# A change to a kernel

A Trainium2 kernel in Tile. Each change is traced through the code before it is run; then its result is given, and at the end why.

## The inputs

From the reference program:

~~~python
D_MODEL = 1024
BATCH = 1
SEQ = 1024
DEPTH = 1
PLE_DIM = 256
GRID_W = 64
H_DIFF = 4
DH_DIFF = 64
DV_DIFF = 2 * DH_DIFF
H_NA = 8
DH_NA = 64
WIN_R = 8
WIN_C = 16
N_BUCKETS = 32
MAX_DIST = 128
Q_BLOCK = 128
W_A = H_DIFF * DV_DIFF
W_B = H_NA * DH_NA
D_MIX = W_A + W_B
SPLITS = (
    2 * H_DIFF * DH_DIFF,
    2 * H_DIFF * DH_DIFF,
    W_A,
    W_A,
    W_B,
    W_B,
    W_B,
    W_B,
)
D_IN = sum(SPLITS)
EPS = 1e-6
NEG = -1e30
kernel_name = "hybrid_diffattn_natten_encoder_layer"
_first_inputs = setup_inputs
_narrow_inputs = setup_inputs
~~~

The reference program's inputs, by name, type and shape:

~~~text
x: float32 [1, 1024, 1024]
p: float32 [1, 1, 1024, 256]
norm_g: float32 [1, 1024]
w_in: float32 [1, 1024, 4096]
w_out: float32 [1, 1024, 1024]
q_norm_a: float32 [1, 64]
k_norm_a: float32 [1, 64]
lam_q1: float32 [1, 64]
lam_k1: float32 [1, 64]
lam_q2: float32 [1, 64]
lam_k2: float32 [1, 64]
subln_g: float32 [1, 128]
t5_bias: float32 [32, 4]
q_norm_b: float32 [1, 64]
k_norm_b: float32 [1, 64]
na_rpb: float32 [1, 8, 15, 31]
w_ple_gate: float32 [1, 1024, 1024]
w_ple_proj: float32 [1, 256, 1024]
~~~

## The kernel

This version passes the check below. Parts that the changes do not touch are left out, as marked.

~~~python
from contextlib import ExitStack
import concourse.bass as bass
import concourse.tile as tile
from concourse import mybir
from concourse._compat import with_exitstack
F32 = mybir.dt.float32
F32R = mybir.dt.float32r
I32 = mybir.dt.int32
AF = mybir.ActivationFunctionType
OP = mybir.AluOpType
DRAM = bass.MemoryType.DRAM
PSUM = bass.MemoryType.PSUM
P = 128
D = 1024
S = 1024
D_IN = 4096
EPS = 1e-6
LAM_INIT = 0.8 - 0.6 * 1.0
BIG = 3.0e38
NB2 = 11
COL = dict(qa=0, ka=512, va=1024, za=1536, qb=2048, kb=2560, vb=3072, zb=3584)
COL0 = (0, 8, 24, 40)
WID = (24, 32, 32, 24)
OSC = 2.0 ** -40
FMAX_SC = 2.0 ** 48 * (1.0 - 2.0 ** -24)
def ap_of(t, off, dims):
    return bass.AP(tensor=t.tensor, offset=t.offset + off, ap=[list(d) for d in dims])
def back(t, off, dims):
    return bass.AP(tensor=t.tensor, offset=t.offset + off, ap=[list(t.ap[0])] + [list(d) for d in dims])
@with_exitstack
def layer_kernel(ctx, tc, x, p, ngr, w_in, w_out, gains, lamv, t5p, rpbp, w_gate, w_ple,
                 onehot, pen, sel, out):
    nc = tc.nc
    sb = ctx.enter_context(tc.tile_pool(name="sb", bufs=1))
    psp = ctx.enter_context(tc.tile_pool(name="psp", bufs=1, space=PSUM))
    dr = ctx.enter_context(tc.tile_pool(name="dr", bufs=1, space=DRAM))
    ctx.enter_context(tc.manual_schedule())
    cnt = [0]
    def nm(s):
        cnt[0] += 1
        return f"{s}_{cnt[0]}"
    def T8(shape, dt=F32, n="t8"):
        return sb.tile(shape, dt, name=nm(n), tag="b8", bufs=16)
    def T4(shape, dt=F32, n="t4"):
        return sb.tile(shape, dt, name=nm(n), tag="b4", bufs=8)
    def TA(shape, dt=F32, n="ta"):
        return sb.tile(shape, dt, name=nm(n), tag="a4", bufs=6)
    def T2(shape, dt=F32, n="t2"):
        return sb.tile(shape, dt, name=nm(n), tag="b2", bufs=NB2)
    def T15(shape, dt=F32, n="t15"):
        return sb.tile(shape, dt, name=nm(n), tag="b2", bufs=NB2)
    def TS(shape, dt=F32, n="ts"):
        return sb.tile(shape, dt, name=nm(n), tag="sm", bufs=16)
    def T16(shape, dt=F32, n="t16"):
        return sb.tile(shape, dt, name=nm(n), tag="s16", bufs=5)
    def TN(shape, dt=F32, n="tn"):
        return sb.tile(shape, dt, name=nm(n), tag="nz", bufs=10)
    def CT(shape, dt=F32, n="c"):
        n = nm(n)
        return sb.tile(shape, dt, name=n, tag=n, bufs=1)
    def PS(shape, n="ps"):
        return psp.tile(shape, F32, name=nm(n), tag="ps", bufs=4)
    def PS2(shape, n="ps2"):
        return psp.tile(shape, F32, name=nm(n), tag="ps2", bufs=2)
    def DT(shape, dt=F32, n="d"):
        n = nm(n)
        return dr.tile(shape, dt, name=n, tag=n, bufs=1)
    def raw(a):
        return a.bitcast(F32) if a.dtype == F32R else a
    def ld(o, i):
        return nc.sync.dma_start(raw(o), raw(i))
    def st(o, i):
        return nc.sync.dma_start(raw(o), raw(i))
    def stp(o, i):
        return nc.gpsimd.dma_start(raw(o), raw(i))
    cast = nc.gpsimd.dma_start
    mm = nc.tensor.matmul
    act = nc.scalar.activation
    V = nc.vector
    G = nc.gpsimd
    pt_ = T8([P, 8, 256], n="p")
    wpr = T8([P, 2, D], n="wpr")
    wpv = w_ple.rearrange("(k q) d -> q k d", q=P)
    xts = {}
    def load_p(i):
        ld(pt_[:, 2 * i:2 * i + 2], p[i * 256:i * 256 + 256, :].rearrange("(t q) d -> q t d", q=P))
    def load_x(i):
        xt = T8([P, 2, D], n="x")
        for u in range(2):
            t = 2 * i + u
            ld(xt[:, u], x[t * P:(t + 1) * P, :])
            xts[t] = xt[:, u]
    load_p(0)
    for c in range(2):
        for k in range(2):
            ld(wpr[:, k, c * 512:c * 512 + 512], wpv[:, k, c * 512:c * 512 + 512])
    load_x(0)
    ngb = T4([P, D], n="ngb")
    ld(ngb, ap_of(ngr, 0, [[0, P], [1, D]]))
    gv = CT([P, 5], n="gv")
    ld(gv, gains)
    jp = T15([P, P], I32, "jp")
    G.iota(jp, pattern=[[1, P]], base=0, channel_multiplier=-1)
    idn = CT([P, P], n="idn")
    V.tensor_scalar(idn, jp, 0.0, None, op0=OP.is_equal)
    nhalf = CT([P, 16], n="nhalf")
    V.memset(nhalf, -0.5)
    ones = CT([P, 1], n="ones")
    V.memset(ones, 1.0)
    PAIRS = (("kb", "vb"), ("ka", "qa"), ("qb", "va"))
    SEQ = [(pi, "P2") for pi in range(3)]
    SEQ += [(pi, n) for pi in range(3) for n in ("P1", "P6", "P7", "P4", "P5", "P3")]
    LEFT = dict(P1="A11", P2="A12", P6="S2", P5="S1", P3="S4", P7="S3", P4="A22")
    RIGHT = dict(P1=((0, 0),), P2=((1, 0),), P6=((1, 1), (0, 1)), P7=(), P4=((1, 0),), P5=((1, 1),), P3=())
    chunks = [(pi, n, k) for pi, n in SEQ for k in range(4)]
    steps = [(pi, n, h) for pi, n in SEQ for h in range(2)]
    raws = {}
    wts = {}
    tk = {}
    def w_load(j):
        if j >= len(chunks):
            return
        pi, n, k = chunks[j]
        raws[j] = []
        for rh, ch in RIGHT[n]:
            r = T2([P, 512], n="wraw")
            c, r0 = COL[PAIRS[pi][ch]], rh * 512 + k * P
            ld(r, w_in[r0:r0 + P, c:c + 512])
            raws[j].append(r)
    def w_sum(j):
        if j >= len(chunks):
            return
        pi, n, k = chunks[j]
        if n == "P6":
            r, o = raws[j]
            G.tensor_tensor(r, r, o, op=OP.subtract)
            t = tk["b11", k]
            G.tensor_tensor(t, t, r, op=OP.add)
            tk["t3", k], tk["t2", k] = r, t
            raws[j] = t
        elif n == "P7":
            raws[j] = tk.pop(("t3", k))
        elif n == "P4":
            r = raws[j][0]
            G.tensor_tensor(r, r, tk["t2", k], op=OP.subtract)
            raws[j] = r
        elif n == "P5":
            r, t = raws[j][0], tk.pop(("t2", k))
            G.tensor_tensor(t, r, t, op=OP.subtract)
            tk["b22", k] = r
            raws[j] = t
        elif n == "P3":
            raws[j] = tk.pop(("b22", k))
        else:
            raws[j] = raws[j][0]
    def w_split(j):
        if j >= len(chunks):
            return
        pi, n, k = chunks[j]
        r = raws.pop(j)
        if n == "P1":
            tk["b11", k] = r
        w = T4([P, 2, 512], F32R, n="w")
        wts[chunks[j]] = w
        act(w[:, 0], r, AF.Copy)
        low = G if n in ("P1", "P3") and (pi, n) != (0, "P1") else V
        low.tensor_tensor(w[:, 1], r, w.bitcast(F32)[:, 0], op=OP.subtract)
    psb = {}
    def step_mm(i, k0, k1):
        pi, pr_, h = steps[i]
        new = pr_ in ("P2", "P1", "P5")
        if new and k0 == 0:
            psb[h] = PS2([P, 2, 512], "ips")
        cont = not new
        lh, ll = XA[LEFT[pr_]]
        for k in range(k0, k1):
            w = wts[pi, pr_, k]
            for u in range(2):
                a = (2 * h + u) * P
                ps = psb[h][:, u]
                mm(ps, lh[:, k, a:a + P], w[:, 0], start=(new and k == 0), stop=False, skip_group_check=cont)
                mm(ps, lh[:, k, a:a + P], w[:, 1], start=False, stop=False, skip_group_check=cont)
                mm(ps, ll[:, k, a:a + P], w[:, 0], start=False, stop=(k == 3), skip_group_check=cont)
    X, Y = {}, {}
    ud = [DT([P, 4, 512], n="ud") for _ in range(3)]
    c11 = {}
    def u_load(i):
        pi, n, h = steps[i]
        c11[h] = TA([P, 2, 512], n="C")
        ld(c11[h], ud[pi][:, 2 * h:2 * h + 2])
    def step_evac(i):
        pi, n, h = steps[i]
        ps = psb[h]
        hs = slice(2 * h, 2 * h + 2)
        if n in ("P6", "P7"):
            u, b = (X, "X") if n == "P6" else (Y, "Y")
            if h == 0:
                u[0] = T8([P, 4, 512], n=b)
            act(u[0][:, hs], ps, AF.Copy)
            return None
        if n == "P1":
            c = c11.pop(h)
            V.tensor_tensor(c, ps, c, op=OP.add)
            return PAIRS[pi][0], 2 * h, c
        c = TA([P, 2, 512], n="C")
        if n == "P2":
            act(c, ps, AF.Copy)
            pst.append(lambda: st(ud[pi][:, hs], c))
            return None
        if n == "P4":
            act(c, ps, AF.Copy)
            return PAIRS[pi][0], 4 + 2 * h, c
        V.tensor_tensor(c, ps, (Y if n == "P5" else X)[0][:, hs], op=OP.add)
        return PAIRS[pi][1], (4 if n == "P5" else 0) + 2 * h, c
    wph = T8([P, 2, D], F32R, n="wph")
    wpl = T8([P, 2, D], F32R, n="wpl")
    def split_ple(c):
        cs = slice(c * 512, c * 512 + 512)
        for k in range(2):
            act(wph[:, k, cs], wpr[:, k, cs], AF.Copy)
            (G if c else V).tensor_tensor(wpl[:, k, cs], wpr[:, k, cs], wph.bitcast(F32)[:, k, cs], op=OP.subtract)
    def warm(n):
        ps = PS([P, P], "warm")
        for i in range(n):
            mm(ps, idn, idn, start=True, stop=True)
# ... lines 226 to 229 left out
    def ple_t(t):
        tp = PS([P, 2, P], "tp")
        for k in range(2):
            nc.tensor.transpose(tp[:, k], pt_[:, t, k * P:(k + 1) * P], idn)
        h = T15([P, 2, P], F32R, "ph")
        l = T15([P, 2, P], F32R, "pl")
        act(h, tp, AF.Copy)
        V.tensor_tensor(l, tp, h.bitcast(F32), op=OP.subtract)
        phl[t] = (h, l)
    def ple_mm(t, c0=0, c1=2):
        h, l = phl[t]
        if c0 == 0:
            po[t] = TA([P, D], n="pp")
        o = po[t]
        for c in range(c0, c1):
            cs = slice(c * 512, c * 512 + 512)
            ps = PS([P, 512], "pps")
            for i, (a, w) in enumerate(((h, wph), (l, wph), (h, wpl))):
                for k in range(2):
                    mm(ps, a[:, k], w[:, k, cs], start=(i + k == 0), stop=(i + k == 3))
            if c == 0:
                act(o[:, cs], ps, AF.Copy, scale=0.5)
            else:
                V.tensor_scalar(o[:, cs], ps, 0.5, None, op0=OP.mult)
        if c1 == 2:
            pst.append(lambda: st(ppd[t], o))
    def ple_st():
        while pst:
            pst.pop(0)()
    XA = {}
    a21d = DT([P, 2, 4, 512], F32R, n="a21")
    def x_tiles(*names):
        for n in names:
            XA[n] = (T8([P, 4, 512], F32R, n="xh"), T8([P, 4, 512], F32R, n="xl"))
    def xq(kc, hf):
        return XA["A%d%d" % (hf + 1, kc // 4 + 1)]
    def xh(kc, a, b):
        return xq(kc, a // 512)[0][:, kc % 4, a % 512:a % 512 + b - a]
    def xl(kc, a, b):
        return xq(kc, a // 512)[1][:, kc % 4, a % 512:a % 512 + b - a]
    xhats = {}
    def x_norm(t):
        xt = xts.pop(t)
        ss = TS([P, 1], n="xss")
        hat = TA([P, D], n="xhat")
        act(hat, xt, AF.Square, accum_out=ss)
        ms = TS([P, 1], n="xms")
        V.tensor_scalar(ms, ss, 1.0 / D, EPS, op0=OP.mult, op1=OP.add)
        rs = TS([P, 1], n="xrs")
        G.tensor_tensor(rs, ms, nhalf[:, 0:1], op=OP.pow)
        V.scalar_tensor_tensor(hat, xt, rs, ngb, op0=OP.mult, op1=OP.mult)
        xhats[t] = hat
    def split(n, ts, src, low):
        h, l = XA[n]
        act(h[:, :, ts], src, AF.Copy)
        low.tensor_tensor(l[:, :, ts], src, h.bitcast(F32)[:, :, ts], op=OP.subtract)
    def x_trans(t):
        hat = xhats.pop(t)
        u = t % 4
        ts = slice(u * P, u * P + P)
        pt = [PS([P, 4, P], "xtp") for _ in range(2)]
        for b in range(2):
            for k in range(4):
                kc = 4 * b + k
                nc.tensor.transpose(pt[b][:, k], hat[:, kc * P:(kc + 1) * P], idn)
        if t < 4:
            split("A11", ts, pt[0], V)
            split("A12", ts, pt[1], V)
            return
        a21 = xsum[1][:, u]
        s1 = xsum[0][:, u]
        act(a21, pt[0], AF.Copy)
        sp = TA([P, 2, 4, P], F32R, n="a21s")
        act(sp[:, 0], pt[0], AF.Copy)
        V.tensor_tensor(s1, pt[1], a21, op=OP.add)
        split("A22", ts, pt[1], V)
        split("S1", ts, s1, V)
        V.tensor_tensor(sp[:, 1], a21, sp.bitcast(F32)[:, 0], op=OP.subtract)
        pst.append(lambda: st(a21d[:, :, :, ts], sp))
    xsum = []
    def xv(t):
        ts = slice((t % 4) * P, (t % 4) * P + P)
        return ts, xsum[0][:, t % 4], lambda n, i: XA[n][i].bitcast(F32)[:, :, ts]
    def x_sums1(t):
        ts, s, f = xv(t)
        a21 = xsum[1][:, t % 4]
        G.tensor_tensor(s, s, f("A11", 0), op=OP.subtract)
        G.tensor_tensor(s, s, f("A11", 1), op=OP.subtract)
        G.tensor_tensor(a21, f("A11", 0), a21, op=OP.subtract)
        G.tensor_tensor(a21, a21, f("A11", 1), op=OP.add)
    def x_splits(t):
        ts, s, f = xv(t)
        split("S2", ts, s, V)
        split("S3", ts, xsum[1][:, t % 4], V)
    def x_sums2(t):
        ts, s, f = xv(t)
        G.tensor_tensor(s, f("A12", 0), s, op=OP.subtract)
        G.tensor_tensor(s, s, f("A12", 1), op=OP.add)
    def x_split4(t):
        ts, s, f = xv(t)
        split("S4", ts, s, V)
    def x_reload():
        XA["A21"] = (T8([P, 4, 512], F32R, n="xh"), T8([P, 4, 512], F32R, n="xl"))
        for i in range(2):
            ld(XA["A21"][i], a21d[:, i])
    qkd = {n: (DT([4, P, S], F32R, n=n + "h"), DT([4, P, S], F32R, n=n + "l")) for n in ("qa", "ka", "qb", "kb")}
    vad = (DT([S, 512], F32R, n="vah"), DT([S, 512], F32R, n="val"))
    vbd = DT([S, 512], n="vb")
    gk = CT([P, 2], n="gk")
    g64 = lambda v: v.rearrange("p u (g d) -> p (u g) d", d=64)
    def qk_norm1(ps):
        ss = T16([P, 16], n="qss")
        for u in range(2):
            sq = PS([P, 512], "sq")
            act(sq, ps[:, u], AF.Square)
            V.tensor_reduce(ss[:, 8 * u:8 * u + 8], sq.rearrange("p (g d) -> p g d", d=64), op=OP.add,
                            axis=mybir.AxisListType.X)
        ms = T16([P, 16], n="qms")
        V.tensor_scalar(ms, ss, 1.0 / 64, EPS, op0=OP.mult, op1=OP.add)
        rs = T16([P, 16], n="qrs")
        G.tensor_tensor(rs, ms, nhalf, op=OP.pow)
        return ps, rs
    def qk_norm2(ps, rs):
        V.tensor_tensor(g64(ps), g64(ps), rs[:, :, None].to_broadcast([P, 16, 64]), op=OP.mult)
    def qk_trans(n, t0, qn, us=(0, 1)):
        if us[0] == 0:
            qst[0] = TA([P, 4, 256], F32R, "sth"), TA([P, 4, 256], F32R, "stl")
        sh, sl = qst[0]
        for u in us:
            tp = PS([P, 4, P], "qtp")
            for g in range(4):
                nc.tensor.transpose(tp[:, g], qn[:, u, g * P:(g + 1) * P], idn)
            if n == "qb":
                i0 = lambda r: tp.rearrange("p g (r j c) -> p g r j c", r=2, j=4)[:, :, r]
                sel_ = lambda s, r: s.rearrange("p g (j r c) -> p g j r c", j=4, r=4)[:, :, :, 2 * u + r]
                for r in range(2):
                    act(sel_(sh, r), i0(r), AF.Copy)
                for r in range(2):
                    V.tensor_tensor(sel_(sl, r), i0(r), sel_(sh.bitcast(F32), r), op=OP.subtract)
            else:
                cs = slice(u * P, u * P + P)
                if n[0] == "k":
                    sc = gk[:, 0:1] if n == "ka" else gk[:, 1:2]
                    act(sh[:, :, cs], tp, AF.Copy, scale=sc)
                    V.scalar_tensor_tensor(sl[:, :, cs], tp, sc, sh.bitcast(F32)[:, :, cs],
                                           op0=OP.mult, op1=OP.subtract)
                else:
                    act(sh[:, :, cs], tp, AF.Copy)
                    low = lambda cs=cs, tp=tp: V.tensor_tensor(sl[:, :, cs], tp, sh.bitcast(F32)[:, :, cs],
                                                               op=OP.subtract)
                    if len(us) == 1:
                        zl.append(low)
                    else:
                        low()
        if us[-1] == 1:
            pst.append(lambda: qk_store(n, t0, sh, sl))
    qst = {}
    def qk_store(n, t0, sh, sl):
        for s, d in zip((sh, sl), qkd[n]):
            if n == "qb":
                q4, r0 = t0 // 4, 4 * ((t0 // 2) % 2)
                for g in range(4):
                    st(ap_of(d, g * P * S + q4 * 512 + r0 * 16, [[S, P], [128, 4], [1, 64]]),
                       s[:, g].rearrange("p (j m) -> p j m", j=4))
            else:
                st(d[:, :, t0 * P:(t0 + 2) * P].rearrange("g p s -> p g s"), s)
    def v_evac(n, t0, c):
        if n == "vb":
            pst.append(lambda: st(vbd[t0 * P:(t0 + 2) * P, :].rearrange("(u q) d -> q u d", q=P), c))
        else:
            h = TA([P, 2, 512], F32R, "vah")
            act(h, c, AF.Copy)
            V.tensor_tensor(c, c, h.bitcast(F32), op=OP.subtract)
            for d, v in zip(vad, (h, c)):
                pst.append(lambda d=d, v=v: st(d[t0 * P:(t0 + 2) * P, :].rearrange("(u q) d -> q u d", q=P), v))
    t5z = []
    def t5_zero():
        t5z.append(T2([32, P], n="t5t"))
        V.memset(t5z[0], 0.0)
    def lam_loads():
        t5t = t5z[0]
        lv = T15([P, 4, 64], n="lv")
        ld(lv, ap_of(lamv, 0, [[0, P], [64, 4], [1, 64]]))
        ld(t5t[:, 0:4], t5p)
        selt = T2([32, 256], n="sel")
        ld(selt, sel)
        return lv, t5t, selt
    nlam = CT([P, 1], n="nlam")
    btd = DT([4, 2048], n="btd")
    def lam_and_t5():
        lv, t5t, selt = lam_in
        pr = T15([P, 2, 64], n="lpr")
        V.tensor_tensor(pr, lv[:, 0:4:2], lv[:, 1:4:2], op=OP.mult)
        dt_ = TS([P, 2], n="ldot")
        V.tensor_reduce(dt_, pr, op=OP.add, axis=mybir.AxisListType.X)
        V.tensor_scalar(dt_, dt_, 88.0, None, op0=OP.min)
        ex = TS([P, 2], n="lex")
        act(ex, dt_, AF.Exp)
        lm = TS([P, 1], n="lam")
        V.tensor_tensor(lm, ex[:, 0:1], ex[:, 1:2], op=OP.subtract)
        V.tensor_scalar(lm, lm, LAM_INIT, -1.0, op0=OP.add, op1=OP.mult)
        V.tensor_scalar(nlam, lm, 1e25, -1e25, op0=OP.min, op1=OP.max)
        bt = [T4([4, D], n="bt") for _ in range(2)]
        ps = PS([P, 512], "t5ps")
        mm(ps[:, 0:256], t5t, selt, start=True, stop=True)
        act(bt[0][:, 896:1024], ps[0:4, 0:128], AF.Copy)
        act(bt[1][:, 0:128], ps[0:4, 128:256], AF.Copy)
        V.tensor_copy(bt[0][:, 0:896], ps[0:4, 0:1].to_broadcast([4, 896]))
        V.tensor_copy(bt[1][:, 128:1024], ps[0:4, 255:256].to_broadcast([4, 896]))
        for g in range(2):
            st(btd[:, g * D:(g + 1) * D], bt[g])
    zraw = {}
    zw = {}
    def z_load(col):
        r = T4([P, 8, P], n="zraw")
        ld(r, w_in[:, col:col + P].rearrange("(k q) d -> q k d", q=P))
        zraw[col] = r
    def z_split(col, k0=0, k1=8):
        r = zraw[col]
        if k0 == 0:
            zw[col] = T8([P, 2, 8, P], F32R, n="zw")
        w = zw[col]
        act(w[:, 0, k0:k1], r[:, k0:k1], AF.Copy)
        def low():
            V.tensor_tensor(w[:, 1, k0:k1], r[:, k0:k1], w.bitcast(F32)[:, 0, k0:k1], op=OP.subtract)
        zl.append(low)
    zl = []
    zp = []
    def z_low():
        while zl:
            zl.pop(0)()
    def z_fin():
        while zp:
            zp.pop(0)()
    def z_mm(col, us):
        z_low()
        w = zw[col]
        for hf in range(2):
            a, b = hf * 512, hf * 512 + 512
            ps = PS([P, 512], "zps")
            for kc in range(8):
                mm(ps, w[:, 0, kc], xh(kc, a, b), start=(kc == 0), stop=False)
                mm(ps, w[:, 0, kc], xl(kc, a, b), start=False, stop=False)
                mm(ps, w[:, 1, kc], xh(kc, a, b), start=False, stop=(kc == 7))
                if kc < 7:
                    yield 3
            th = T2([P, 512], n="zth")
            act(th, ps, AF.Tanh, scale=0.5)
            def fin(th=th, ps=ps, hf=hf):
                V.scalar_tensor_tensor(th, th, 1.0, ps, op0=OP.add, op1=OP.mult)
                us[hf] = th
                if col < COL["qb"]:
                    st(uad[(col - COL["za"]) // P][:, hf * 512:hf * 512 + 512], th)
            zp.append(fin)
            yield 3
    uad = DT([4, P, S], n="uad")
    ybd = (DT([4, P, S], F32R, n="ybh"), DT([4, P, S], F32R, n="ybl"))
    kb = {}
    qb = {}
    Rt = {}
    Vw = {}
    def load_k(pr):
        k1 = T8([P, 2, S], F32R, n="K1")
        h, l = qkd["kb"]
        for (dst, s) in ((k1[0:64], h), (k1[64:128], l), (K2[pr % 2][0:64], h)):
            ld(dst, s[pr].rearrange("(h d) s -> d h s", h=2))
        kb[pr] = k1
    def load_q(pr, R):
        q1 = T4([P, 2, 512], F32R, n="Q1")
        h, l = qkd["qb"]
        for (dst, s) in ((q1[0:64], h), (q1[64:128], h), (Q2[R][0:64], l)):
            ld(dst, s[pr, :, R * 512:(R + 1) * 512].rearrange("(h d) s -> d h s", h=2))
        qb[pr, R] = q1
    def load_r(pr):
        r = []
        for h in range(2):
            t = TA([P, 752], n="R")
            ld(t, ap_of(rpbp, (2 * pr + h) * 23 * 48 + 1, [[48, 8], [1, 16], [1, 752]]))
            r.append(t)
        Rt[pr] = r
    def load_v(pr, R, j):
        w = WID[j]
        v = T15([P, 3, P], n="Vw")
        for m in range(3):
            r0 = 4 * R + 4 * m
            ld(v[0:4 * w, m], ap_of(vbd, (r0 * 64 + COL0[j]) * 512 + pr * P, [[64 * 512, 4], [512, w], [1, P]]))
        Vw[pr, R, j] = v
    na = {}
    def na_s(pr, R, j):
        w = WID[j]
        n = 12 * w
        r0 = 4 if R else 0
        pss = PS2([P, 2, 512], "nsp")
        for h in range(2):
            for i, (q, k) in enumerate(((qb[pr, R], kb[pr]), (Q2[R], K2[pr % 2]))):
                kv = k[:, h].rearrange("p (r c) -> p r c", c=64)[:, r0:r0 + 12, COL0[j]:COL0[j] + w]
                mm(pss[:, h, 0:n].rearrange("p (r c) -> p r c", c=w), q[:, h, j * P:(j + 1) * P], kv,
                   start=(i == 0), stop=(i == 1))
        na[pr, R, j] = pss
    def na_e(pr, R, j):
        w = WID[j]
        n = 12 * w
        U0 = 0 if R else 4
        V0 = 8 if j == 0 else 0
        pss = na[pr, R, j]
        s = TA([P, 2, 384], n="nas")
# ... lines 536 to 538 left out
        for h in range(2):
            V.tensor_tensor_reduce(out=s[:, h, 0:n].rearrange("p (r c) -> p r c", c=w),
                                   in0=pss[:, h, 0:n].rearrange("p (r c) -> p r c", c=w),
                                   in1=back(Rt[pr][h][:, :], (15 - U0) * 48 + 31 - V0, [[-48, 12], [-1, w]]),
                                   scale=-1.0, scalar=BIG,
                                   op0=OP.add, op1=OP.min, accum_out=m[:, h:h + 1])
            act(s[:, h, 0:n], s[:, h, 0:n], AF.Exp, bias=m[:, h:h + 1], scale=-1.0, accum_out=z[:, h:h + 1])
    def na_n(pr, R, j):
        n = 12 * WID[j]
        s, z = na[pr, R, j]
        rz = TN([P, 2], n="narz")
        V.reciprocal(rz, z)
        for h in range(2):
            V.tensor_scalar(s[:, h, 0:n], s[:, h, 0:n], rz[:, h:h + 1], None, op0=OP.mult)
    pts = {}
    def na_t(pr, R, j):
        k4 = 4 * WID[j]
        s = na.pop((pr, R, j))[0]
        tp = PS2([P, 2, 512], "ntp")
        for h in range(2):
            for m in range(3):
                nc.tensor.transpose(tp[0:k4, h, m * P:(m + 1) * P], s[:, h, m * k4:(m + 1) * k4], idn)
        o = T4([P, 2, 3, P], n="PT")
        act(o[0:k4].rearrange("p h m q -> p h (m q)"), tp[0:k4, :, 0:384], AF.Copy)
        pts[pr, R, j] = o
    ybt = {}
    ub = {}
    def na_pv(pr, R, j):
        k4 = 4 * WID[j]
        r = pts.pop((pr, R, j))
        v = Vw.pop((pr, R, j))
        ps = PS([P, P], "npv")
        for m in range(3):
            for h in range(2):
                mm(ps[64 * h:64 * h + 64], v[0:k4, m, 64 * h:64 * h + 64], r[0:k4, h, m],
                   start=(m == 0), stop=(m == 2))
        pvs[pr, R, j] = ps
    pvs = {}
    def na_y(pr, R, j):
        ps = pvs.pop((pr, R, j))
        y = T15([P, 8, 16], n="nay")
        view = lambda a: a.rearrange("p (R r j c) -> p R r j c", R=2, r=8, j=4)[:, R, :, j]
        V.tensor_tensor(y, ps.rearrange("p (r c) -> p r c", c=16),
                        ub[pr][R].rearrange("p (r j c) -> p r j c", r=8, j=4)[:, :, j], op=OP.mult)
        if (R, j) == (0, 0):
            ybt[pr] = T8([P, 2, S], F32R, n="yb")
        t = ybt[pr]
        act(view(t[:, 0]), y, AF.Copy)
        G.tensor_tensor(view(t[:, 1]), y, view(t.bitcast(F32)[:, 0]), op=OP.subtract)
        if (R, j) == (1, 3):
            for i in range(2):
                stp(ybd[i][pr], t[:, i])
    K2 = []
    Q2 = []
    def na_consts_k():
        for _ in range(2):
            k = T8([P, 2, S], F32R, n="K2")
            for h in range(2):
                cast(k[64:128, h], pen)
            K2.append(k)
    def na_consts_q():
        for R in range(2):
            q = T4([P, 2, 512], F32R, n="Q2")
            for h in range(2):
                cast(q[64:128, h], onehot[:, R * 512:(R + 1) * 512])
            Q2.append(q)
    def load_r0():
        t = T8([P, 2, 752], n="R0")
        Rt[0] = [t[:, h] for h in range(2)]
        for h in range(2):
            ld(t[:, h], ap_of(rpbp, h * 23 * 48 + 1, [[48, 8], [1, 16], [1, 752]]))
    sclw = CT([P, 2], n="sclw")
    wor = {}
    def load_wout(half, kc):
        r = T4([P, D], n="wor")
        ld(r, w_out[half * 512 + kc * P:half * 512 + (kc + 1) * P, :])
        wor[half, kc] = r
    def split_wout(half, kc):
        g, k = divmod(kc, 2)
        if k == 0:
            wo[half, g] = (T8([P, 2, D], F32R, n="woh"), T8([P, 2, D], F32R, n="wol"))
        h, l = wo[half, g]
        sc = sclw[:, half:half + 1]
        r = wor.pop((half, kc))
        act(h[:, k], r, AF.Copy, scale=sc)
        zl.append(lambda: V.scalar_tensor_tensor(l[:, k], r, sc, h.bitcast(F32)[:, k], op0=OP.mult, op1=OP.subtract))
    kd = {}
    qd = {}
    vd = {}
    Td = {}
    def load_kd(h):
        k = T8([P, 2, S], F32R, n="K")
        for i in range(2):
            ld(k[64 * i:64 * i + 64], qkd["ka"][i][h].rearrange("(m d) s -> d m s", m=2))
        kd[h] = k
    def load_qd(h, hf):
        r = []
        for i in range(2):
            q = T4([P, 2, 512], F32R, n="Q")
            for g in range(2):
                ld(q[64 * g:64 * g + 64], qkd["qa"][i][h, :, hf * 512:(hf + 1) * 512].rearrange("(m d) s -> d m s", m=2))
            r.append(q)
        qd[h, hf] = r
    def load_vd(h):
        r = []
        for i in range(2):
            v = T4([P, 8, P], F32R, n="V")
            ld(v, vad[i][:, h * P:(h + 1) * P].rearrange("(k q) d -> q k d", q=P))
            r.append(v)
        vd[h] = r
    def load_t(h):
        t = T8([P, 1920], n="T")
        ld(t, ap_of(btd, h * 2048, [[1, P], [1, 1920]]))
        Td[h] = t
    wo = {}
    def early():
        load_kd(0)
        load_qd(0, 0)
        load_t(0)
    zseq = [("zb", 0), ("zb", 1), ("za", 0), ("zb", 2), ("za", 1), ("zb", 3), ("za", 2), ("za", 3)]
    def z_stream():
        for i, (n, g) in enumerate(zseq):
            col = COL[n] + g * P
            if i + 2 < len(zseq):
                z_load(COL[zseq[i + 2][0]] + zseq[i + 2][1] * P)
            u = {}
            if n == "zb":
                ub[g] = u
            k = 0
            for c in z_mm(col, u):
                k += 1
                if k in (8, 12) and i + 1 < len(zseq):
                    z_split(COL[zseq[i + 1][0]] + zseq[i + 1][1] * P, k - 8, k - 4)
                yield c
    zs = z_stream()
    done = [0]
    def fill(n):
        z_low()
        while done[0] < n:
            c = next(zs, None)
            if c is None:
                return
            done[0] += c
    units = [(pr, R, j) for pr in range(4) for R in range(2) for j in range(4)]
    def pre(i):
        if i >= len(units):
            return
        pr, R, j = units[i]
        if j == 0:
            if R == 0:
                load_q(pr, 1)
            elif pr + 1 < 4:
                load_q(pr + 1, 0)
        if (R, j) == (0, 2) and pr + 1 < 4:
            load_k(pr + 1)
        if (R, j) == (1, 2) and pr + 1 < 4:
            load_r(pr + 1)
        if i + 2 < len(units):
            load_v(*units[i + 2])
    LA = 8
    w_load(0)
    w_load(1)
    load_p(1)
    load_x(1)
    w_load(2)
    w_load(3)
    load_p(2)
    load_p(3)
    load_x(2)
    w_load(4)
    w_load(5)
    load_x(3)
    warm(4)
    ple_t(0)
    warm(4)
    split_ple(0)
    ple_t(1)
    split_ple(1)
    x_tiles("A11", "A12", "A22")
    for j in range(4):
        w_sum(j)
    x_norm(0)
    ple_mm(0)
    ple_t(2)
    w_split(0)
    x_norm(1)
    ple_mm(1)
    ple_t(3)
    w_split(1)
    x_trans(0)
    ple_mm(2)
    ple_st()
    w_split(2)
    x_trans(1)
    x_norm(2)
    ple_mm(3)
    ple_st()
    w_split(3)
    for j in range(6, LA):
        w_load(j)
    w_sum(4)
    w_sum(5)
    x_norm(3)
    for i in range(2):
        V.tensor_scalar(gk[:, i:i + 1], gv[:, 2 * i:2 * i + 1], gv[:, 2 * i + 1:2 * i + 2], 0.125,
                        op0=OP.mult, op1=OP.mult)
    def s0():
        ple_t(4)
        x_trans(2)
        ple_mm(4)
        x_trans(3)
        x_norm(4)
    def s1():
        ple_t(5)
        ple_mm(5)
        x_norm(5)
        ple_t(6)
        ple_t(7)
    def s2():
        x_tiles("S1")
        xsum.extend([T8([P, 4, 4, P], n="xsum"), T8([P, 4, 4, P], n="xa")])
        x_trans(4)
        ple_mm(6)
        x_norm(6)
    def s3():
        x_tiles("S2", "S3")
        x_trans(5)
        x_sums1(4)
        x_norm(7)
        ple_mm(7)
    def s4():
        x_splits(4)
        x_trans(6)
        x_sums1(5)
    def s5():
        x_splits(5)
        x_trans(7)
        x_sums1(6)
    def s6():
        x_splits(6)
        x_sums1(7)
        x_tiles("S4")
        u_load(6)
    def s7():
        x_splits(7)
        x_sums2(4)
        u_load(7)
    def s8():
        x_sums2(5)
        x_sums2(6)
        x_split4(4)
    def s9():
        x_sums2(7)
        x_split4(5)
        x_split4(6)
    NS = len(steps)
    hooks = {
        0: s0, 1: s1, 2: s2, 3: s3, 4: s4, 5: s5, 6: s6, 7: s7, 8: s8, 9: s9, 10: lambda: x_split4(7),
        18: lambda: u_load(18),
        19: lambda: u_load(19),
        20: lambda: t5_zero(),
        22: lambda: lam_in.extend(lam_loads()),
        24: lambda: lam_and_t5(),
        30: lambda: u_load(30),
        31: lambda: u_load(31),
        NS - 7: x_reload,
        NS - 5: lambda: na_consts_k(),
        NS - 3: lambda: (load_k(0), load_r0()),
        NS - 2: lambda: (na_consts_q(), load_q(0, 0), z_load(COL["zb"])),
        NS - 1: lambda: (load_v(0, 0, 0), load_v(0, 0, 1), z_split(COL["zb"], 0, 4), z_split(COL["zb"], 4, 8),
                         pre(0), z_load(COL["zb"] + P)),
    }
    lam_in = []
    normed = []
    for i in range(len(steps) + 2):
        w_sum(LA - 2 + 2 * i)
        w_sum(LA - 1 + 2 * i)
        w_load(LA + 2 * i)
        if i < len(steps):
            step_mm(i, 0, 2)
        ready, normed = normed, []
        got = step_evac(i - 1) if 0 < i <= len(steps) else None
        for n, t0, c, rs in ready:
            qk_norm2(c, rs)
        if got:
            n, t0, c = got
            if n[0] == "v":
                v_evac(n, t0, c)
            else:
                normed.append((n, t0, c, qk_norm1(c)[1]))
        w_split(4 + 2 * i)
        w_load(LA + 1 + 2 * i)
        ple_st()
        if i in hooks:
            hooks[i]()
        if i < len(steps):
            step_mm(i, 2, 3)
        if i == len(steps):
            na_s(*units[0])
            na_e(*units[0])
            na_n(*units[0])
        w_split(5 + 2 * i)
        if i < len(steps):
            step_mm(i, 3, 4)
        for n, t0, c, rs in ready:
            qk_trans(n, t0, c)
    z_low()
    ple_st()
    V.tensor_scalar(sclw[:, 0:1], gv[:, 4:5], 0.5 * (1.0 - LAM_INIT), None, op0=OP.mult)
    V.memset(sclw[:, 1:2], 0.5)
    yaT = []
    xpd = [DT([P, D], n="xpd") for _ in range(8)]
    def load_yb(t):
        yt = T4([P, 2, 4, P], F32R, n="ybt")
        for i in range(2):
            ld(yt[:, i], ybd[i][:, :, t * P:(t + 1) * P].rearrange("g p s -> p g s"))
        return yt
    def load_xr(t, c):
        xt = T2([P, 512], n="xr")
        ld(xt, x[t * P:(t + 1) * P, c * 512:(c + 1) * 512])
        return xt
    def outb():
# ... lines 861 to 864 left out
        for t in range(8):
# ... lines 866 to 868 left out
            for c in range(2):
                cs = slice(c * 512, c * 512 + 512)
                xt = xn
                if (t, c) != (7, 1):
                    xn = load_xr(t + c, 1 - c)
                ps = PS([P, 512], "obp")
                for k in range(4):
# ... lines 876 to 879 left out
                    if k < 3:
                        yield 3
                ev = T2([P, 512], n="oev")
                act(ev, ps, AF.Copy)
                G.tensor_tensor(ev, ev, xt, op=OP.add)
                st(xpd[t][:, cs], ev)
                yield 3
    ob = outb()
    def fillb(n):
        while n > 0:
            c = next(ob, None)
            if c is None:
                return
            n -= c
    sd = {}
    def d_s(i, m):
# ... lines 896 to 903 left out
        for c in range(2):
            cs = slice(c * 512, c * 512 + 512)
            for g in range(2):
                mm(ps[:, cs], q[g][:, m, u * P:(u + 1) * P], k[:, cs], start=(g == 0), stop=(g == 1))
        tls.append(ps)
    def d_e(i, m):
        h, qt = divmod(i, 8)
        tls, z = sd[i]
        ps = tls[m]
        s = TA([P, S], n="s")
        mx = TS([P, 1], n="dm")
        tls[m] = (s,)
        V.tensor_tensor_reduce(out=s, in0=ps, in1=back(Td[h][:, :], 1919 - (896 - P * qt), [[-1, S]]), scale=-1.0,
                               scalar=BIG, op0=OP.add, op1=OP.min, accum_out=mx)
        act(s, s, AF.Exp, bias=mx, scale=-1.0, accum_out=z[:, m:m + 1])
    rzs = {}
    def d_a(i):
        (s1, s2), z = [v[0] for v in sd[i][0]], sd[i][1]
        if i % 2 == 0:
            rzs[i // 2] = TS([P, 2, 2], n="drz")
        rz = rzs[i // 2][:, i % 2]
        V.reciprocal(rz, z)
        c = TS([P, 1], n="dc")
        V.tensor_scalar(c, rz[:, 1:2], z[:, 0:1], nlam, op0=OP.mult, op1=OP.mult)
        act(s2, s2, AF.Copy, scale=c)
        G.tensor_tensor(s1, s1, s2, op=OP.add)
    aT = {}
    tps = {}
    def d_t(i, g):
        if i % 2 == 0 and g == 0:
            aT[i // 2] = (T8([P, 8, 256], F32R, n="aTh"), T8([P, 8, 256], F32R, n="aTl"))
        ah, al = aT[i // 2]
        s1 = sd[i][0][0][0]
        if g:
            sd.pop(i)
        cs = slice((i % 2) * P, (i % 2) * P + P)
        tp = PS([P, 4, P], "dtp")
        for k in range(4):
            kc = 4 * g + k
            nc.tensor.transpose(tp[:, k], s1[:, kc * P:(kc + 1) * P], idn)
        act(ah[:, 4 * g:4 * g + 4, cs], tp, AF.Copy)
        tps[i, g] = tp
    def d_l(i, g):
        ah, al = aT[i // 2]
        cs = slice((i % 2) * P, (i % 2) * P + P)
        V.tensor_tensor(al[:, 4 * g:4 * g + 4, cs], tps.pop((i, g)), ah.bitcast(F32)[:, 4 * g:4 * g + 4, cs],
                        op=OP.subtract)
    pvst = {}
    uts = {}
    def load_u(pi):
        h, q2 = divmod(pi, 4)
        uts[pi] = T15([P, 256], n="ut")
        ld(uts[pi], uad[h, :, q2 * 256:(q2 + 1) * 256])
    def d_pv(pi, k0):
        h, q2 = divmod(pi, 4)
# ... lines 959 to 969 left out
    def d_pv2(pi):
        pb, ut = pvst[pi]
        ps = pb[:, 0:256]
        oc = T15([P, 256], n="oc")
        V.tensor_tensor(oc, ps, ut, op=OP.mult)
        sq = T15([P, 256], n="osq")
        act(sq, ps, AF.Square, scale=OSC)
        pvst[pi] = (oc, sq)
    fst = {}
    def d_ss(pi):
        oc, sq = pvst[pi]
        ps = PS([P, 512], "dss")
        for j in range(2):
            mm(ps[:, j:j + 1], sq[:, j * P:(j + 1) * P], ones, start=True, stop=True)
        fst[pi] = ps
    def d_f(pi):
        t = TS([P, 2], n="ft")
        V.tensor_tensor(t, fst[pi][:, 0:2], rzs[pi][:, :, 0], op=OP.mult)
        fst[pi] = t
    def d_f2(pi):
        f = TS([P, 2], n="f")
        t = fst[pi]
        r1 = rzs.pop(pi)[:, :, 0]
        G.tensor_tensor(t, t, r1, op=OP.mult)
        ind = TS([P, 2], n="ind")
        G.tensor_scalar(ind, t, FMAX_SC, OSC, op0=OP.is_le, op1=OP.mult)
        G.tensor_scalar(t, t, 1.0 / P, EPS * OSC * OSC, op0=OP.mult, op1=OP.add)
        G.tensor_tensor(f, t, nhalf[:, 0:2], op=OP.pow)
        G.tensor_tensor(ind, ind, r1, op=OP.mult)
        G.tensor_tensor(f, f, ind, op=OP.mult)
        fst[pi] = f
    def d_fb(pi):
        f = fst[pi]
        pb = PS([P, 512], "dfb")
        ps = pb[:, 0:256].rearrange("p (a b) -> p a b", a=2)
        for j in range(2):
            nc.tensor.transpose(ps[:, j], f[:, j:j + 1].to_broadcast([P, P]), idn)
        fst[pi] = pb
    def d_y(pi):
        h, q2 = divmod(pi, 4)
        oc, _ = pvst.pop(pi)
        ps = fst.pop(pi)[:, 0:256]
        y = T15([P, 256], n="y")
        V.tensor_tensor(y, oc, ps, op=OP.mult)
        if q2 == 0 and h % 2 == 0:
            yaT.append((T8([P, 2, S], F32R, n="yah"), T8([P, 2, S], F32R, n="yal")))
        yh, yl = yaT[h // 2]
        cs = slice(q2 * 256, q2 * 256 + 256)
        act(yh[:, h % 2, cs], y, AF.Copy)
        G.tensor_tensor(yl[:, h % 2, cs], y, yh.bitcast(F32)[:, h % 2, cs], op=OP.subtract)
# ... lines 1020 to 1022 left out
    def load_wg(kc):
        wgr[kc] = T4([P, D], n="wgr")
        ld(wgr[kc], w_gate[kc * P:(kc + 1) * P, :])
    def split_wg(kc):
        if kc % 2 == 0:
            wgh.append(T8([P, 2, D], F32R, n="wgh"))
            wgl.append(T8([P, 2, D], F32R, n="wgl"))
        r = wgr.pop(kc)
        h, l = wgh[kc // 2], wgl[kc // 2]
        act(h[:, kc % 2], r, AF.Copy)
        zl.append(lambda: V.tensor_tensor(l[:, kc % 2], r, h.bitcast(F32)[:, kc % 2], op=OP.subtract))
# ... lines 1034 to 1049 left out
        V.tensor_tensor(xt, pss, xt, op=OP.add)
        x1[t] = xt
    def x1_trans(t):
        xt = x1[t]
        h = T4([P, 8, P], F32R, n="x1h")
        l = T4([P, 8, P], F32R, n="x1l")
        for g in range(2):
            tp = PS([P, 4, P], "x1p")
            for k in range(4):
                kc = 4 * g + k
                nc.tensor.transpose(tp[:, k], xt[:, kc * P:(kc + 1) * P], idn)
            act(h[:, 4 * g:4 * g + 4], tp, AF.Copy)
            V.tensor_tensor(l[:, 4 * g:4 * g + 4], tp, h.bitcast(F32)[:, 4 * g:4 * g + 4], op=OP.subtract)
        x1T[t] = (h, l)
# ... lines 1064 to 1081 left out
    NI = 32
    def pre_d(i):
        if i >= NI:
            return
        h, qt = divmod(i, 8)
        if qt == 1:
            load_qd(h, 1)
        if qt == 3:
            load_vd(h)
        if qt == 5 and h + 1 < 4:
            load_qd(h + 1, 0)
            load_kd(h + 1)
            load_t(h + 1)
    NU = len(units)
    RATE = 10.0
# ... lines 1097 to 1128 left out
    NP = NI // 2
# ... lines 1130 to 1144 left out
    WSPLIT = {(4, 0): [(1, 2)], (4, 1): [(1, 3)], (31, 0): [(0, 0)], (31, 1): [(0, 1)], (32, 0): [(0, 2)], (32, 1): [(0, 3)]}
# ... lines 1146 to 1218 left out
    pen = np.zeros((64, 16, 64), np.float32)
# ... lines 1220 to 1230 left out
def kernel(**inputs):
# ... lines 1232 to 1238 left out
    oh, pen, sel = _consts()
# ... lines 1240 to 1251 left out
    for n, v in arr.items():
# ... lines 1253 to 1255 left out
        args.append(nc.dram_tensor(f"in_{n}_dram", v.shape, dt, kind="ExternalInput").ap())
    args.append(nc.dram_tensor("out_0_dram", (S, D), F32, kind="ExternalOutput").ap())
# ... lines 1258 to 1262 left out
~~~

## The check

Each version is built for the chip and then run in the instruction-level simulator with its race detector on. The run must end, and the outputs must be finite and agree with the reference within bounds. A version can fail by a data race, a semaphore race, a deadlock, NaN or inf, wrong values, a read of memory that it has not written, or a refusal by the build. The simulator fills memory that was never written with NaN and refuses most reads of bytes that still belong to an earlier tile. Tile gives a tile its slot at its first write; tiles of one tag take their slots in the order in which the code first writes them, while other ready work may be reordered; a deadlock over slots is found when the kernel is built.

## Change 1, to the kernel above

~~~diff
--- before.py
+++ after.py
@@ -107,7 +107,7 @@
     V.memset(nhalf, -0.5)
     ones = CT([P, 1], n="ones")
     V.memset(ones, 1.0)
-    PAIRS = (("kb", "vb"), ("ka", "qa"), ("qb", "va"))
+    PAIRS = (("kb", "vb"), ("qb", "qa"), ("ka", "va"))
     SEQ = [(pi, "P2") for pi in range(3)]
     SEQ += [(pi, n) for pi in range(3) for n in ("P1", "P6", "P7", "P4", "P5", "P3")]
     LEFT = dict(P1="A11", P2="A12", P6="S2", P5="S1", P3="S4", P7="S3", P4="A22")
@@ -135,7 +135,7 @@
             r, o = raws[j]
             G.tensor_tensor(r, r, o, op=OP.subtract)
             t = tk["b11", k]
-            G.tensor_tensor(t, t, r, op=OP.add)
+            V.tensor_tensor(t, t, r, op=OP.add)
             tk["t3", k], tk["t2", k] = r, t
             raws[j] = t
         elif n == "P7":
@@ -146,7 +146,7 @@
             raws[j] = r
         elif n == "P5":
             r, t = raws[j][0], tk.pop(("t2", k))
-            G.tensor_tensor(t, r, t, op=OP.subtract)
+            V.tensor_tensor(t, r, t, op=OP.subtract)
             tk["b22", k] = r
             raws[j] = t
         elif n == "P3":
@@ -163,8 +163,7 @@
         w = T4([P, 2, 512], F32R, n="w")
         wts[chunks[j]] = w
         act(w[:, 0], r, AF.Copy)
-        low = G if n in ("P1", "P3") and (pi, n) != (0, "P1") else V
-        low.tensor_tensor(w[:, 1], r, w.bitcast(F32)[:, 0], op=OP.subtract)
+        V.tensor_tensor(w[:, 1], r, w.bitcast(F32)[:, 0], op=OP.subtract)
     psb = {}
     def step_mm(i, k0, k1):
         pi, pr_, h = steps[i]
@@ -295,43 +294,40 @@
         if t < 4:
             split("A11", ts, pt[0], V)
             split("A12", ts, pt[1], V)
+            for b in range(2):
+                act(xf[b][:, u], pt[b], AF.Copy)
             return
-        a21 = xsum[1][:, u]
-        s1 = xsum[0][:, u]
+        a21 = T2([P, 4, P], n="xa21")
+        s = xsum[0][:, u]
+        d = T2([P, 4, P], n="xd")
         act(a21, pt[0], AF.Copy)
         sp = TA([P, 2, 4, P], F32R, n="a21s")
         act(sp[:, 0], pt[0], AF.Copy)
-        V.tensor_tensor(s1, pt[1], a21, op=OP.add)
+        V.tensor_tensor(s, pt[1], a21, op=OP.add)
         split("A22", ts, pt[1], V)
-        split("S1", ts, s1, V)
-        V.tensor_tensor(sp[:, 1], a21, sp.bitcast(F32)[:, 0], op=OP.subtract)
+        V.tensor_tensor(d, xf[0][:, u], pt[0], op=OP.subtract)
+        V.tensor_tensor(sp[:, 1], pt[0], sp.bitcast(F32)[:, 0], op=OP.subtract)
+        split("S1", ts, s, V)
+        V.tensor_tensor(s, s, xf[0][:, u], op=OP.subtract)
         pst.append(lambda: st(a21d[:, :, :, ts], sp))
+        xd[t] = d
     xsum = []
+    xf = []
+    xd = {}
     def xv(t):
-        ts = slice((t % 4) * P, (t % 4) * P + P)
-        return ts, xsum[0][:, t % 4], lambda n, i: XA[n][i].bitcast(F32)[:, :, ts]
-    def x_sums1(t):
-        ts, s, f = xv(t)
-        a21 = xsum[1][:, t % 4]
-        G.tensor_tensor(s, s, f("A11", 0), op=OP.subtract)
-        G.tensor_tensor(s, s, f("A11", 1), op=OP.subtract)
-        G.tensor_tensor(a21, f("A11", 0), a21, op=OP.subtract)
-        G.tensor_tensor(a21, a21, f("A11", 1), op=OP.add)
+        return slice((t % 4) * P, (t % 4) * P + P), xsum[0][:, t % 4]
     def x_splits(t):
-        ts, s, f = xv(t)
+        ts, s = xv(t)
         split("S2", ts, s, V)
-        split("S3", ts, xsum[1][:, t % 4], V)
-    def x_sums2(t):
-        ts, s, f = xv(t)
-        G.tensor_tensor(s, f("A12", 0), s, op=OP.subtract)
-        G.tensor_tensor(s, s, f("A12", 1), op=OP.add)
+        split("S3", ts, xd.pop(t), V)
+        G.tensor_tensor(s, xf[1][:, t % 4], s, op=OP.subtract)
     def x_split4(t):
-        ts, s, f = xv(t)
+        ts, s = xv(t)
         split("S4", ts, s, V)
-    def x_reload():
-        XA["A21"] = (T8([P, 4, 512], F32R, n="xh"), T8([P, 4, 512], F32R, n="xl"))
-        for i in range(2):
-            ld(XA["A21"][i], a21d[:, i])
+    XA["A21"] = []
+    def x_reload(i):
+        XA["A21"].append(T8([P, 4, 512], F32R, n="xr"))
+        ld(XA["A21"][i], a21d[:, i])
     qkd = {n: (DT([4, P, S], F32R, n=n + "h"), DT([4, P, S], F32R, n=n + "l")) for n in ("qa", "ka", "qb", "kb")}
     vad = (DT([S, 512], F32R, n="vah"), DT([S, 512], F32R, n="val"))
     vbd = DT([S, 512], n="vb")
@@ -591,11 +587,10 @@
     K2 = []
     Q2 = []
     def na_consts_k():
-        for _ in range(2):
-            k = T8([P, 2, S], F32R, n="K2")
-            for h in range(2):
-                cast(k[64:128, h], pen)
-            K2.append(k)
+        k = T8([P, 2, S], F32R, n="K2")
+        for h in range(2):
+            cast(k[64:128, h], pen)
+        K2.append(k)
     def na_consts_q():
         for R in range(2):
             q = T4([P, 2, 512], F32R, n="Q2")
@@ -715,6 +710,7 @@
     ple_t(1)
     split_ple(1)
     x_tiles("A11", "A12", "A22")
+    xf.extend([T8([P, 4, 4, P], n="xf") for _ in range(2)])
     for j in range(4):
         w_sum(j)
     x_norm(0)
@@ -756,44 +752,35 @@
         ple_t(7)
     def s2():
         x_tiles("S1")
-        xsum.extend([T8([P, 4, 4, P], n="xsum"), T8([P, 4, 4, P], n="xa")])
+        xsum.append(T8([P, 4, 4, P], n="xsum"))
         x_trans(4)
         ple_mm(6)
         x_norm(6)
     def s3():
         x_tiles("S2", "S3")
         x_trans(5)
-        x_sums1(4)
+        x_splits(4)
         x_norm(7)
         ple_mm(7)
     def s4():
-        x_splits(4)
         x_trans(6)
-        x_sums1(5)
+        x_splits(5)
     def s5():
-        x_splits(5)
         x_trans(7)
-        x_sums1(6)
+        x_splits(6)
     def s6():
-        x_splits(6)
-        x_sums1(7)
+        x_splits(7)
         x_tiles("S4")
+        x_split4(4)
+        x_split4(5)
         u_load(6)
     def s7():
-        x_splits(7)
-        x_sums2(4)
+        x_split4(6)
+        x_split4(7)
         u_load(7)
-    def s8():
-        x_sums2(5)
-        x_sums2(6)
-        x_split4(4)
-    def s9():
-        x_sums2(7)
-        x_split4(5)
-        x_split4(6)
     NS = len(steps)
     hooks = {
-        0: s0, 1: s1, 2: s2, 3: s3, 4: s4, 5: s5, 6: s6, 7: s7, 8: s8, 9: s9, 10: lambda: x_split4(7),
+        0: s0, 1: s1, 2: s2, 3: s3, 4: s4, 5: s5, 6: s6, 7: s7,
         18: lambda: u_load(18),
         19: lambda: u_load(19),
         20: lambda: t5_zero(),
@@ -801,19 +788,15 @@
         24: lambda: lam_and_t5(),
         30: lambda: u_load(30),
         31: lambda: u_load(31),
-        NS - 7: x_reload,
-        NS - 5: lambda: na_consts_k(),
-        NS - 3: lambda: (load_k(0), load_r0()),
-        NS - 2: lambda: (na_consts_q(), load_q(0, 0), z_load(COL["zb"])),
-        NS - 1: lambda: (load_v(0, 0, 0), load_v(0, 0, 1), z_split(COL["zb"], 0, 4), z_split(COL["zb"], 4, 8),
-                         pre(0), z_load(COL["zb"] + P)),
+        NS - 7: lambda: (na_consts_k(), load_k(0)),
+        NS - 5: lambda: (load_r0(), x_reload(0)),
+        NS - 2: lambda: (na_consts_q(), load_q(0, 0), x_reload(1), z_load(COL["zb"]), load_v(0, 0, 0), load_v(0, 0, 1)),
+        NS - 1: lambda: (na_consts_k(), z_split(COL["zb"], 0, 4), z_split(COL["zb"], 4, 8), z_load(COL["zb"] + P)),
+        NS: lambda: pre(0),
     }
     lam_in = []
     normed = []
     for i in range(len(steps) + 2):
-        w_sum(LA - 2 + 2 * i)
-        w_sum(LA - 1 + 2 * i)
-        w_load(LA + 2 * i)
         if i < len(steps):
             step_mm(i, 0, 2)
         ready, normed = normed, []
@@ -826,6 +809,9 @@
                 v_evac(n, t0, c)
             else:
                 normed.append((n, t0, c, qk_norm1(c)[1]))
+        w_sum(LA - 2 + 2 * i)
+        w_sum(LA - 1 + 2 * i)
+        w_load(LA + 2 * i)
         w_split(4 + 2 * i)
         w_load(LA + 1 + 2 * i)
         ple_st()
~~~

### Trace

1. The diff, hunk by hunk.
 - `PAIRS` reorders the column pairs: pair 1 is `("qb","qa")`, pair 2 is `("ka","va")`.
 - `w_sum`: two in-place operations on tag `b2` tiles move from `G` to `V`. `w_split`: the low part is always on `V`.
 - `x_trans`: `xf` copies are written for t<4. For t>=4, `a21` and `d` become `T2` tiles (tag `b2`, 11 slots), and `s` and `d` are formed on `V`.
 - `x_sums1`/`x_sums2` go. `x_splits` splits S2 and S3 and updates `s` on `G`. `x_reload(i)` loads one half.
 - `na_consts_k` makes one `K2` tile per call. `xf` is two `T8` tiles (tag `b8`, 16 slots). `xsum` is one tile.
 - Hooks s2 to s9 are compressed, and the hooks near NS move.
 - The two `w_sum` calls and the first `w_load` of each trip move behind the evacuation.

2. Does the new `PAIRS` break a name? `step_evac` returns `PAIRS[pi][0]` or `[1]`, and `qk_trans`, `qk_store` and `v_evac` branch on the name only. `load_k(0)` needs `kb` (pair 0) and `load_q` needs `qb` (pair 1, steps 18 to 29), both ahead of NS-7=35 and NS-2=40. Sound.

3. Moved `w_sum`: trip i sums chunks 6+2i and 7+2i and splits 4+2i and 5+2i. Chunk c is summed at (c-6)/2 and split at (c-4)/2, one trip later. P6 needs `tk["b11",k]`, which is set by the split of chunk c-4 at trip (c-8)/2, also earlier. Definitions are in order.

4. Operands: `V.tensor_tensor(d, xf[0][:, u], pt[0], ...)` has one PSUM input, as has `V.tensor_tensor(s, pt[1], a21, ...)`; the Trainium skill's PSUM page allows VectorE at most one PSUM tensor input. `G` touches only `xf` and `s`, in SBUF. `xf[b][:, u]` is written for u=0..3 by `x_trans(0..3)`, all before `x_trans(4)`. Legal and written.

5. Late hooks: `na_consts_k()` at 35 appends `K2[0]` before `load_k(0)` reads `K2[pr % 2]`; the second call at 41 precedes `load_k(1)`. `XA["A21"]` gets entries 0 and 1 at 37 and 40, and LEFT never names A21, so only `z_mm` (partly left out) needs it. `pre(0)` at trip 42 runs in the hook, before `na_s`. Names resolve.

6. Tag `b8` at s3. Live when `x_splits(4)` begins: x tile 3 (t=6,7), `wph`, `wpl`, A11 (2), A12 (2), `xf` (2), `xsum`, A22 (2), S1 (2), a total of 14. S2 makes 16 and S3 would make 18. Does S3 block for ever, since `x_norm(7)` and `ple_mm(7)` stand after it? ACT holds the first write of S3's high tile. However, `wph` and `wpl` are last read by the matmuls of `ple_mm(7)`, on PE. Their inputs from `ple_t(7)` were made in s1, and the two `pps` tiles find room in the 4 `ps` slots, because the `xtp` tiles of `x_trans(5)` are drained before S3. PE therefore goes ahead and releases exactly two slots. This one resolves.

7. Tag `b2`, 11 slots. Chunk numbers: P2 takes 0..11, then pair 0's P1 takes 12..15, P6 16..19 (two tiles each, `r` and `o`), P7 20..23 (none). Trip i loads 8+2i and 9+2i.
 - A P2 tile dies at its split. A P1 tile stays on as `b11`, then `t2`, until the P5 split. A P6 `o` dies in `w_sum`; its `r` dies at the P7 split.
 - `d` of `x_trans(t)` lives until `x_splits(t)`; `a21` dies at the `s` addition.

8. Trip 2, at the hook: chunks 9, 10, 11, 12, 13 make 5, and `ph`/`pl` of t=6 and 7 make 4, so 9. `a21` makes 10 and `d4` makes 11. It fits exactly. After `ple_mm(6)` and the split of 9: 10, 11, 12, 13, one ph/pl pair, `d4`, so 7.

9. Trip 3: load 14 makes 8, split 10 leaves 7, load 15 makes 8. `a21` makes 9 and `d5` 10. `a21`, `d4` and the ph/pl pair of t=7 then go, leaving 6, and split 11 leaves 5: chunks 12..15 and `d5`.

10. Trip 4: chunks 16 and 17 bring 4 tiles, so 9. In s4 `x_trans(6)` adds `a21` (10) and `d6` (11). `x_splits(5)` frees `d5`, and `a21` goes. Left are 9: four P1 tiles, `r16`, `o16`, `r17`, `o17`, `d6`.

11. Trip 5: `w_sum(16)` and `w_sum(17)` free `o16` and `o17`, leaving 7. `w_load(18)` makes 9; `w_split(14)` frees nothing, since chunk 14 is P1; `w_load(19)` makes 11. Now s5 runs `x_trans(7)` first: `act(a21, pt[0], AF.Copy)` is the first write of a twelfth tile. What can release a slot?
 - `d6`: read only in `x_splits(6)`, which s5 calls after `x_trans(7)`. Its high half is `act(h..., src)` on ACT, behind the blocked copy.
 - P1 tiles 12..15, `r16`, `r17`, `r18`, `r19`: each still has a later `w_split` read on ACT, behind the copy.
 - `o18`, `o19`: read by `G.tensor_tensor(r, r, o, ...)` in `w_sum(18)` and `w_sum(19)` at trip 6. Ahead of these on `G` stands `G.tensor_tensor(s, xf[1][:, t % 4], s, ...)` of `x_splits(6)`. It overwrites `s`, so it must follow `split("S2", ts, s, V)`, whose `act` is also behind the blocked copy.

 So ACT waits for a slot, and every holder waits on ACT, directly or through `G`. Unlike step 6, no engine that runs freely holds a release.

12. Can the loads of 18 and 19 give way to `a21`? First writes of one tag keep code order, and both loads precede s5, so no. The printed code before this change had no `x_trans` tile in `b2`: with four P1 tiles, `r16`, `r17` and four of 18 and 19 it reached 10 at this trip, within 11.

13. Could reordering save it? `x_splits(6)` depends on nothing in `x_trans(7)`, so a scheduler free to lift its ACT and `V` work past the blocked copy and the addition that waits for it would release `d6`. The kernel enters `tc.manual_schedule()`, which points to the traced order being kept on each engine. That is the remaining doubt.

14. Weighing: definitions, operands, DRAM order and `b8` close. The `b2` cycle at trip 5 does not depend on timing, provided engine order is the traced order, and it would be met at build. No race or wrong value was found to rank beside it. The expected result is a deadlock over the slots of `b2`, at `a21` of `x_trans(7)`.

Verdict before the run: it deadlocks (chance of passing: 13 in 100).

### Result

The version deadlocked.

~~~text
DeadlockException: Deadlock detected!
Tile xa21_217_836 (needed by I-838, InstActivation from kernel.py::303) is waiting for a slot of tag 'b2' of pool 'sb' (bufs=11); all of that tag's slots are held by wraw_154_550, wraw_156_555, wraw_175_640, wraw_177_645, wraw_197_737, wraw_200_744, wraw_210_813, wraw_211_815, wraw_213_820, wraw_214_822, xd_205_762.
If the tiles on a line above must be live at the same time, raise bufs= for their tag or give some of them another tag.
  line 1244, in kernel: with tile.TileContext(nc) as tc:
~~~

## Trying a fix

Step 11 of the trace found it: `xa21_217_836` (I-838) is the `a21` of `x_trans(7)`, and the eleven holders are ten `wraw` tiles and `xd_205_762`, the `d6`. `d6` must be released before that copy, so s5 has to run `x_splits(6)` first.

~~~diff
--- before.py
+++ after.py
@@ -767,6 +767,6 @@
         x_splits(5)
     def s5():
+        x_splits(6)
         x_trans(7)
-        x_splits(6)
     def s6():
         x_splits(7)
~~~

Splitting first releases `d6`, leaving ten; `a21` makes eleven. The addition on `V` is the only reader of `a21` and precedes the write of `d7`, which can take the freed slot. `w_sum(18)` and `w_sum(19)` then drop `o18` and `o19`. In `b8`, `xf[0]` goes in `x_trans(7)`, so S4 fits at sixteen. The remaining risk is a later slot cycle hidden by this one, around the tightly packed hooks from 35 to 42 and the left-out lines. Chance of passing: 77 in 100.

The patched version passed the check.

The run confirms that the patched version passes; it was not run on a chip. The patch cures the fault: no instruction or tile changes, only the order of two calls, and every part of the change stays. It gives up having the copies of `x_trans(7)` queued before the splits of tile 6. "`d6` must be released before that copy" is too strong, since keeping the `d` tiles out of `b2` would also leave `a21` a slot. Keeping only `a21` out would not: `d7` would then be the twelfth tile, blocked on `V` ahead of the low halves of `x_splits(6)`. `b2` reaches eleven of eleven again, without slack.

## Why change 1 failed

The deciding rule is that a first write whose tag has every slot held waits until a holder is released, and that wait can never end when `tc.manual_schedule()` keeps the traced order on each engine and every releasing read stands behind it on the same engine, directly or through another engine. The message shows the wait; the cycle comes from the code. Before the change these temporaries lived in `xsum`, in tag `b8`, so no copy in `x_trans` waited for a `b2` slot.

On a chip. The build stops while the instructions are being ordered, so no program exists and nothing reaches a chip.

The trace in hindsight. Step 11 decided it and holds, as does step 10's count of nine tiles. The doubt in step 13, whether ACT and `V` work could be lifted past the blocked copy under `tc.manual_schedule()`, was a guess about the builder; the result settles that it was not lifted here. Step 6's finding that `b8` resolves at s3 agrees with the build having reached s5 and with the pass of the patched version, which leaves s3 as it was. Step 5's aside that `z_mm` is partly left out is false: `z_mm` is printed whole, and it reads `XA["A21"]` through `xh` and `xl`. The verdict does not rest on it.

To carry over. When a change moves temporaries into a tag shared with a prefetch stream, count that tag's live tiles trip by trip, and for each holder ask whether its releasing read stands behind the blocked first write on the same engine, directly or through another engine.
